# A change to a kernel

A Trainium2 kernel in raw Bass. Each change is traced through the code before it is run; then its result is given, and at the end why.

## The inputs

From the reference program:

~~~python
D_MODEL = 1024
BATCH = 1
SEQ = 512
DEPTH = 1
DEC_BATCH = 1
DEC_SEQ = 2048
PAST_LEN = 128
HEAD_DIM = 64
N_HEADS = 8
N_KV_HEADS = 2
ATTN_W = N_HEADS * HEAD_DIM
KV_W = N_KV_HEADS * HEAD_DIM
CONV_W = D_MODEL - ATTN_W
CONV_GROUPS = 8
CONV_K = 31
WINDOW = 128
BLOCK = 128
D_FF = 2816
FFN_CONV_K = 3
IN_W = ATTN_W + 2 * KV_W + 2 * CONV_W
NEG_INF = -1e30
kernel_name = "hymba_swa_conformer_convffn_encoder"
_drawn_inputs = setup_inputs
def setup_inputs(seed: int = 0) -> dict:
    key = jax.random.key(seed)
    ks = jax.random.split(key, 20)
    f32 = jnp.float32
    nrm = lambda k, shape, s: jax.random.normal(k, shape, dtype=f32) * s
    L = DEPTH
    return {
        "x_prompt": nrm(ks[0], (BATCH, SEQ, D_MODEL), 1.0),
        "x_sample": nrm(ks[1], (DEC_BATCH, DEC_SEQ, D_MODEL), 1.0),
        "norm1_g": 1.0 + nrm(ks[2], (L, D_MODEL), 0.02),
        "w_in": nrm(ks[3], (L, D_MODEL, IN_W), D_MODEL ** -0.5),
        "q_norm_g": 1.0 + nrm(ks[4], (L, HEAD_DIM), 0.02),
        "k_norm_g": 1.0 + nrm(ks[5], (L, HEAD_DIM), 0.02),
        "attn_sink": nrm(ks[6], (L, N_HEADS), 0.5),
        "conv_dw_w": nrm(ks[7], (L, CONV_K, CONV_W), CONV_K ** -0.5),
        "conv_dw_b": nrm(ks[8], (L, CONV_W), 0.02),
        "conv_ln_g": 1.0 + nrm(ks[9], (L, CONV_W), 0.02),
        "conv_ln_b": nrm(ks[10], (L, CONV_W), 0.02),
        "w_out": nrm(ks[11], (L, D_MODEL, D_MODEL), D_MODEL ** -0.5),
        "norm2_g": 1.0 + nrm(ks[12], (L, D_MODEL), 0.02),
        "ffn_w_gate": nrm(ks[13], (L, D_MODEL, D_FF), D_MODEL ** -0.5),
        "ffn_w_up": nrm(ks[14], (L, D_MODEL, D_FF), D_MODEL ** -0.5),
        "ffn_dw_w": nrm(ks[15], (L, FFN_CONV_K, D_FF), FFN_CONV_K ** -0.5),
        "ffn_dw_b": nrm(ks[16], (L, D_FF), 0.02),
        "ffn_w_down": nrm(ks[17], (L, D_FF, D_MODEL), D_FF ** -0.5),
    }
def setup_inputs(seed=0):
    import zlib
    import numpy as np
    out = dict(_drawn_inputs(seed))
    spreads = {}
    factors = {'norm1_g': 5.109,
     'q_norm_g': 8.0,
     'k_norm_g': 8.0,
     'attn_sink': 4.739,
     'conv_dw_b': 11.722,
     'conv_ln_g': 19.151,
     'conv_ln_b': 17.843,
     'norm2_g': 4.075,
     'ffn_dw_b': 5.963}
    for name, (base, spread) in spreads.items():
        noise = np.random.default_rng([zlib.crc32(name.encode()), seed]).standard_normal(out[name].shape)
        drawn = base * np.exp(spread * noise) if base else spread * noise
        out[name] = __import__('jax').numpy.asarray(drawn.astype(out[name].dtype))
    for name, factor in factors.items():
        out[name] = (out[name] * factor).astype(out[name].dtype)
    return out
~~~

## The kernel

This version passes the check below. Parts that the changes do not touch are left out, as marked.

~~~python
from contextlib import ExitStack
import numpy as np
import concourse.bass as bass
from concourse import mybir
F32 = mybir.dt.float32
F32R = mybir.dt.float32r
ALU = mybir.AluOpType
ACT = mybir.ActivationFunctionType
P = 128
D_MODEL = 1024
PROMPT, SAMPLE = 512, 2048
TOKENS = PROMPT + SAMPLE
HEADS, KV_HEADS, HEAD_DIM = 8, 2, 64
GROUP = HEADS // KV_HEADS
ATTN_W = HEADS * HEAD_DIM
KV_W = KV_HEADS * HEAD_DIM
CONV_W = D_MODEL - ATTN_W
TAPS = 31
HALO = TAPS // 2
WINDOW = 128
D_FF = 2816
FFN_TAPS = 3
KT = D_MODEL // P
CT = CONV_W // P
FT = D_FF // P
AT = ATTN_W // P
TB = 512
CHUNKS = TOKENS // TB
BLOCKS = TB // P
# ... lines 30 to 34 left out
PIECES = 4
PK = KT // PIECES
PLAIN, PAIRS = 4, 1
TP = 406
TC = 2 * -(-(TOKENS + 1 - 2 * PAIRS * TP) // (2 * PLAIN))
OUT_COLS = TC * PLAIN + 2 * TP * PAIRS
PAD_COLS = OUT_COLS + 2
TH = TC + 2
# ... lines 43 to 48 stand in the diff
HALF = GU_TILES + D_TILES
RING = 4
AHEAD = 2
NEG = -1e30
PROMPT_U = PROMPT + 2 * HALO
U_COLS = PROMPT_U + SAMPLE + 2 * HALO
# ... lines 55 to 67 left out
SLOT = []
START = {}
for _p in PHASES:
    START[_p] = len(SLOT)
# ... lines 72 to 78 left out
SLOTS = len(SLOT)
AT_SLOT = {s: n for n, s in enumerate(SLOT)}
OUTPUT = {}
for _n, _s in enumerate(SLOT):
# ... lines 83 to 90 left out
WEIGHT = [s[2] + (PROJ if s[0] == "O" else 0) if s[0] in "AO" else None for s in SLOT]
STORES = [s[0] in "AO" and WEIGHT.index(WEIGHT[n]) == n for n, s in enumerate(SLOT)]
SPLIT = [s[0] not in "AO" or STORES[n] for n, s in enumerate(SLOT)]
SPLITS = [sum(SPLIT[:n + 1]) for n in range(SLOTS)]
# ... lines 95 to 101 stand in the diff
    first = n == 0 and c in (0, 1)
    last = n == BLOCKS - 1 and c in (0, CHUNKS - 1)
# ... lines 104 to 116 left out
PE_SIDE = {n: [] for n in range(SLOTS + 1)}
ACT_SIDE = {n: [] for n in range(SLOTS + 1)}
DVE_SIDE = {n: [] for n in range(SLOTS + 1)}
POOL_SIDE = {n: [] for n in range(SLOTS + 1)}
# ... lines 121 to 125 left out
for _c in range(CHUNKS):
    _b = AT_SLOT["A", _c, 0]
    if _c + 1 < CHUNKS:
        for _f, _t in ((2, 0), (4, 2)):
# ... lines 130 to 140 left out
    ACT_SIDE[_b + 7].append(("qk_root", _c))
    ACT_SIDE[_b + 8].append(("v_out", _c))
    DVE_SIDE[_b + 8].append(("qk_inverse", _c))
    ACT_SIDE[_b + 9].append(("qk_high", _c))
# ... lines 145 to 153 stand in the diff
    ACT_SIDE[_n1].append(("norm2", _c))
    for _k in range(KT):
        DVE_SIDE[_n2[_k]].append(("norm2", _c, _k))
        POOL_SIDE[_n2[_k]].append(("norm2", _c, _k))
for _c in range(CHUNKS):
# ... lines 159 to 165 stand in the diff
    DVE_SIDE[_l + _at[3]].append(("ln_add2", _c, 0))
    ACT_SIDE[_l + _at[4]].append(("ln_square", _c, 1))
    DVE_SIDE[_l + _at[5]].append(("ln_add2", _c, 1))
    PE_SIDE[_l + _at[5]].append(("ln_var", _c))
# ... lines 170 to 175 left out
for _N in range(BLOCKS * CHUNKS):
    _c, _n, _ks = block_of(_N)
    _b = block_slot(_N)
    if _n == 0:
        POOL_SIDE[_b - 2].append(("load_kv", _c))
# ... lines 181 to 189 stand in the diff
        ACT_SIDE[_b + _t + 2].append(("exp", _N, _t))
    DVE_SIDE[_b + 6].append(("denom", _N))
    for _g in range(KV_HEADS):
        ACT_SIDE[_b + 6 + _g].append(("normalise", _N, _g))
# ... lines 194 to 209 left out
for _c in range(CHUNKS):
    _f, _l = CONV_AT[_c]
# ... lines 212 to 214 left out
    for _pair, (_x, _y) in enumerate(((_f, _mid - 1), (_mid + 2, _l))):
# ... lines 216 to 218 left out
        POOL_SIDE[_x - 2].append(("load_window", _c, _pair))
        for _i in range(_y - _x + 1):
            CONV_OPS_AT[_x + _i] = (_at + _done[_i], _at + _done[_i + 1])
# ... lines 222 to 228 stand in the diff
PICK_COLS = QUAD + KV_HEADS
C_PICK = 2 * P
# ... lines 231 to 244 left out
KH = KT // 2
ROW_PAIRS = FT // 2
GROUPS = 2 * ROW_PAIRS
# ... lines 248 to 250 left out
B_OF = {1: "B11", 2: "B21", 3: "B22", 4: "T4", 5: "T1", 6: "T2", 7: "T3"}
# ... lines 252 to 255 left out
HI_RING, DOWN_RING = 5, 4
LEAD = 3
def down_parts(F):
    return 4 * len(PASSES[F])
PROD = []
for _q in range(PAIRS):
# ... lines 262 to 269 left out
                PROD += [("D", _q, PASS_OF[_i - 1], _j) for _j in range(down_parts(PASS_OF[_i - 1]))]
            PROD += [("P", _q, _g, _p) for _p in (2, 3, 7)]
# ... lines 272 to 278 stand in the diff
DOWN_AT = {k: d for d, k in enumerate(DOWNS)}
ALL_GROUPS = GROUPS * PAIRS
def at(gi, p):
    return AT_PROD["P", gi // GROUPS, gi % GROUPS, p]
# ... lines 283 to 286 left out
def ends_pass(gi):
    return PROD[at(gi, 4) + 1][0] == "D"
SP_AT = {k: [] for k in range(PRODS + 1)}
ACT_AT = {k: [] for k in range(PRODS + 4)}
DVE_AT = {k: [] for k in range(PRODS + 4)}
for _gi in range(ALL_GROUPS):
    for _e, _p in enumerate((1, 5, 6)):
        ACT_AT[at(_gi, _p) + 1].append(("copy", _gi, _e))
# ... lines 295 to 301 stand in the diff
    for _i, _s in enumerate(SUM_ORDER):
        DVE_AT[_b + _i].append(("sum", _gi, _s))
_t = -LEAD
FIRST_SPLITS = 0
for _k in range(PRODS):
    _t = max(_t, _k - (1 if PROD[_k][0] == "D" and PROD[_k][3] >= DOWN_RING else LEAD))
# ... lines 308 to 312 left out
for _gi in range(ALL_GROUPS):
    for _x, _p in enumerate((2, 3, 7, 4)):
        _t = at(_gi, _p) + 1
        if _gi % 2 == 0:
            ACT_AT[_t].append(("tap0", _gi, _x))
        elif _x < 3 or not ends_pass(_gi):
            DVE_AT[_t].append(("product", _gi, _x))
            ACT_AT[_t].append(("mid_high", _gi, _x))
for _gi in range(ALL_GROUPS):
    for _x, _p in enumerate((2, 3, 7, 4)):
        _t = at(_gi, _p) + 1
# ... lines 324 to 331 stand in the diff
    for _a, _k in (("A11", at(_gi - 2, 1)), ("A12", at(_gi - 2, 2)), ("A22", at(max(_gi - 3, 0), 4)), ("A21", at(_gi - 2, 7))):
        SP_AT[max(_k, at(_gi - 2, 1)) + 1].append(("weights", _gi, _a))
for _d in range(DOWN_RING, len(DOWNS)):
    SP_AT[DOWNS[_d - DOWN_RING] + 1].append(("down", _d))
for _q in range(PAIRS):
    if _q > 0:
        _g = GROUPS * _q - 1
        for _b, _p in (("B11", 1), ("B21", 2), ("B22", 3), ("B12", 7)):
            SP_AT[at(_g, _p) + 1].append(("window", _q, _b))
        _n = at(GROUPS * _q, 1)
        for _i, _t in enumerate(("T1", "T2", "T3", "T4")):
            DVE_AT[_n - 6 + _i].append(("window_sum", _q, _t))
        for _i, _b in enumerate(B_ORDER):
# ... lines 345 to 347 left out
        for _i, _b in enumerate(B_ORDER[5:]):
# ... lines 349 to 366 left out
def out_bank(e):
    return e % 3 if e < A_OUTPUTS else (e - A_OUTPUTS + A_OUTPUTS % 3) % 4
# ... lines 369 to 373 left out
def encoder_layer(nc, x, x_tok, w_in, w_out, w_ffn, w_down, w_pass, params, consts, y):
    with ExitStack() as ctx:
# ... lines 376 to 381 left out
        cat_d = dram("cat_scratch", (CHUNKS, 2, P, KT, TB))
        x2_d = dram("x2_scratch", (KT, P, PAD_COLS))
        h2_d = dram("h2_scratch", (KT, P, PAD_COLS))
# ... lines 385 to 389 left out
        def sem(name):
            return ctx.enter_context(nc.semaphore(name))
        bank = [ctx.enter_context(nc.psum_tensor(f"bank{i}", [P, 512], F32)) for i in range(8)]
        A_MISC, SCORE, TRANS, SHARE = 3, (4, 5), (4, 5, 6), 7
        par = sb("par", [P, PARAM_COLS])
        ones = sb("ones", [P, P])
        ident = sb("ident", [P, P])
        eps = sb("eps", [P, 2])
# ... lines 398 to 401 left out
        t_rt = pair("t_rt", [P, BLOCKS])
# ... lines 403 to 407 left out
        def run(offset, *specs):
            got = []
            for name, shape, dt in specs:
                size = 4 * int(np.prod(shape[1:]))
                assert offset + size <= place_end, (name, offset + size, place_end)
                got.append(nc.alloc_sbuf_tensor_at(name, shape, dt, offset=base0 + offset))
                offset += -(-size // 32) * 32
            return got
        WT = 4 * KT * P
        wboth = [run(2 * WT * i, (f"weights{i}", [P, 2, KT, P], F32R))[0] for i in range(RING)]
        wlo, whi = [t[:, 0] for t in wboth], [t[:, 1] for t in wboth]
# ... lines 419 to 426 left out
        R_HW = R_SM + 2 * up(4 * TH) + 2 * up(4 * TC)
        R_SIDE = R_HW + 2 * up(4 * KT * TH)
# ... lines 429 to 441 left out
        h_hi, h_lo = [h_hi0, h_hi1], [h_lo0, h_lo1]
# ... lines 443 to 445 left out
        qk_all, q_inv, q_root, v_raw, rs1, vb, pick, spread, q_sq0, q_sq1 = run(
# ... lines 447 to 452 left out
        s0, s1, q0, q1, kw, vw, bias, win0, win1, cc, ln_acc, ln_st, ln_a, ln_b, zeros, ah, al, qt_hi, kw_hi = run(
# ... lines 454 to 458 left out
            ("attn_hi", [P, AT, P], F32), ("attn_lo", [P, AT, P], F32), ("qt_hi", [P, AT, P], F32R),
            ("kw_hi", [P, TB + 2 * P], F32R))
        q_sq = [q_sq0, q_sq1, *sig, ub[0]]
        Q_AT = R_SIDE + 2 * 4 * GROUP * BAND
# ... lines 463 to 471 stand in the diff
        e_at = [R_D + 4 * B_BYTES + E_BYTES * i for i in range(3)]
        w_at = [R_HW + W_BYTES * i for i in range(13)] + [W_BYTES * i for i in range(5 + HI_RING)] +             [R_SIDE + 8 * B_BYTES + V_BYTES]
# ... lines 474 to 517 left out
        s_set = sem("constants_set")
        s_zst = sem("pads_stored")
        s_rw = [sem(f"weight_loaded{i}") for i in range(RING)]
        s_whi = sem("weight_hi_ready")
        s_wlo = sem("weight_lo_ready")
        s_wst = [sem(f"weight_stored{i}") for i in range(RING)]
        s_used = sem("weight_used")
        s_dn = sem("down_output_ready")
        s_const = sem("tables_loaded")
        s_x0 = [sem(f"first_x_loaded{p}") for p in range(PIECES)]
        s_x0q = sem("first_x_squared")
        s_x0a = sem("first_x_added")
# ... lines 530 to 540 left out
        s_hhi = sem("h_hi_ready")
        s_hlo = sem("h_lo_ready")
# ... lines 543 to 545 left out
        s_qrt = sem("qk_root_ready")
# ... lines 547 to 549 left out
        s_qsp = sem("qk_scale_spread")
        s_qn = sem("qk_normed")
# ... lines 552 to 558 stand in the diff
        s_ust = [sem(f"glu_stored{i}") for i in range(CT)]
        s_win = [sem(f"conv_window_loaded{i}") for i in range(2)]
        s_cv = sem("conv_step_done")
        s_l = {k: sem(f"ln_{k}") for k in ("added", "sum", "mean", "centred", "squared", "sq_added", "var", "log",
                                           "scale", "scaled", "swish", "hi", "lo")}
        s_lst = [sem(f"ln_stored{i}") for i in range(2)]
        s_shared = sem("shared_bank_read")
# ... lines 566 to 583 left out
        s_ast = sem("attention_stored")
        s_cat = sem("cat_loaded")
# ... lines 586 to 621 left out
        def y_outputs(k):
            q, F, j = PROD[k][1:]
            per = 4 // (2 * len(PASSES[F]))
            return [(2 * KT * (len(PASSES) * q + F) + 2 * o + i, o, 1 - i)
                    for o in range(per * j, per * (j + 1)) for i in range(2)]
# ... lines 627 to 636 left out
        def _(sp):
# ... lines 638 to 655 left out
            def load_xt(c, b):
# ... lines 657 to 659 left out
                else:
                    sp.wait_ge(s_hlo, PIECES)
                    sp.wait_ge(s_x0q, PIECES)
                sp.dma_start(xt[B % 2][:], x_tok[BLOCKS * c + b]).then_inc(s_xt[B % 2], 16)
            def load_xs(c, p):
                X = PIECES * (c - 1) + p
                sp.wait_ge(s_hlo, PIECES + max(X - 1, 0))
# ... lines 667 to 683 stand in the diff
                    sp.wait_ge(s_h2st, x2_stores(c - 1))
                else:
                    sp.wait_ge(s_hlo, PIECES * CHUNKS)
                    sp.wait_ge(s_tsq, BLOCKS * (CHUNKS - 1))
                for o in range(KT):
                    sp.dma_start(x2[:, o, :], x[:, o, TB * c:TB * (c + 1)]).then_inc(s_xb[o], 16)
# ... lines 690 to 761 left out
            sp.dma_start(ident[:], consts[:, P:2 * P]).then_inc(s_const, 16)
            sp.dma_start(spread_raw[:], consts[:, C_SPREAD:C_BIAS]).then_inc(s_const, 16)
            sp.dma_start(bias[:], consts[:, C_BIAS:C_SLOPE]).then_inc(s_const, 16)
# ... lines 765 to 784 stand in the diff
                        load_xt(c, 0)
                        load_xt(c, 1)
# ... lines 787 to 796 left out
                if s[0] == "D" and s[2] == 1 and s[1] + 1 < PLAIN and 1 <= s[3] < 1 + PIECES:
                    load_window(s[1] + 1, s[3] - 1)
                if s[0] == "G" and s[2] == 0 and s[4] == 1 and 1 <= s[3] < 1 + KT:
# ... lines 800 to 806 stand in the diff
                    load_pair_window(0, PAIR_LOADS[n])
                if n == LAST + GU_TILES:
# ... lines 809 to 825 left out
        def _(pool):
            def store_weight(n):
                pool.wait_ge(s_wlo, SPLITS[n])
                pool.dma_start(split_d[WEIGHT[n]], wboth[n % RING][:].bitcast(F32)).then_inc(s_wst[n % RING], 16)
            def store_qk(c, m):
                pool.wait_ge(s_qn, NORMED * c + m + 1)
                dst = k_d if m == 0 else q_d[m - 1]
                pool.dma_start(dst[:, TB * c:TB * (c + 1)], qk[m]).then_inc(s_qst[m], 16)
            def store_u(c, j):
# ... lines 835 to 846 stand in the diff
                for i in range(2):
                    j = 2 * pair_ + i
                    pool.wait_ge(s_ust[j], 16 * (c + 1 if c in (0, CHUNKS - 1) else c + 2))
                    pool.dma_start(win[i][:], u_d[j, :, u_window(c):u_window(c) + TB + 2 * HALO]).then_inc(s_win[i], 16)
            def load_kv(c):
                if c > 0:
                    pool.wait_ge(s_qk, GROUP * BLOCKS * c)
                    pool.wait_ge(s_pv, BLOCKS * c)
# ... lines 855 to 862 left out
            def load_q(c, n):
# ... lines 864 to 870 left out
            def store_attn(c, n):
                N = BLOCKS * c + n
                pool.wait_ge(s_ahi, N + 1)
                pool.dma_start(cat_d[c, 0, :, 0:AT, P * n:P * (n + 1)], ah[:]).then_inc(s_ast, 16)
# ... lines 875 to 884 stand in the diff
            def store_h2(c, k):
                pool.wait_ge(s_h2, KT * c + k + 1)
                pool.dma_start(h2_d[k, :, padded(c):padded(c) + TB], x2[:, k, :]).then_inc(s_h2st, 16)
# ... lines 888 to 936 left out
        def _(act):
            def weight_high(n):
                act.wait_ge(s_rw[n % RING], 16 * (n // RING + 1))
                if n >= RING:
                    act.wait_ge(s_used, n - RING + 1)
                    if STORES[n - RING]:
                        act.wait_ge(s_wst[n % RING], 16 * STORED[n - RING])
                nc.scalar.activation(whi[n % RING], wraw[n % RING][:], ACT.Copy).then_inc(s_whi, 1)
# ... lines 945 to 951 left out
            def token_root(c):
                act.wait_ge(s_tsq, BLOCKS * c)
# ... lines 954 to 957 left out
            def scale_copy(c):
                act.wait_ge(s_nst, c)
                if c > 1:
# ... lines 961 to 971 stand in the diff
                    hi = nc.scalar.activation(h_hi[0][:, k, :], x0[:, k, :], ACT.Copy, scale=col("g1", k))
                hi.then_inc(s_hhi, 1)
            def first_scale():
# ... lines 975 to 978 left out
                nc.scalar.activation(rs0[:], rs0[:], ACT.Exp, scale=-0.5).then_inc(s_rs1, 1)
# ... lines 980 to 1009 left out
            def qk_high(c):
                act.wait_ge(s_qri, c + 1)
                nc.scalar.activation(q_hi[:], q_inv[:], ACT.Copy).then_inc(s_qis, 1)
            def v_copy(c):
# ... lines 1014 to 1016 left out
                nc.scalar.activation(v_raw[:], bank[out_bank(OUTPUT["A", c, F_V])][:], ACT.Copy).then_inc(s_vr, 1)
            def v_out(c):
# ... lines 1019 to 1025 stand in the diff
                if CT * c + j >= 2:
                    act.wait_ge(s_u, CT * c + j - 1)
# ... lines 1028 to 1041 left out
            def attn_q_high(N):
# ... lines 1043 to 1098 left out
            def ln_scale(c):
                act.wait_ge(s_l["var"], c + 1)
                act.wait_ge(s_l["centred"], c + 1)
                nc.scalar.activation(ln_st[:], bank[SHARE][:], ACT.Ln, bias=eps[:, 1:2],
                                     scale=1.0 / CONV_W).then_inc(s_shared, 1)
                act.wait_ge(s_shared, SHARED["ln_var", c])
                nc.scalar.activation(ln_st[:], ln_st[:], ACT.Exp, scale=-0.5).then_inc(s_l["scale"], 1)
            def ln_swish(c, j):
# ... lines 1107 to 1119 stand in the diff
                if o >= 2:
                    act.wait_ge(s_n2a, (KT - 1) * c + max(o - 2, 1))
                elif c > 0:
                    act.wait_ge(s_n2a, (KT - 1) * c)
                nc.scalar.activation(sq[o % 2][:], x2[:, o, :], ACT.Square).then_inc(s_x2q, 1)
# ... lines 1125 to 1210 left out
            def pair_mid_high(gi, x):
# ... lines 1212 to 1215 left out
                act.wait_ge(s_m, H_PLAIN + 4 * u + x + 1)
                if F > 0 or q > 0:
# ... lines 1218 to 1231 stand in the diff
                before = SLOT[n - 1] if n > 0 else (None,)
                now = SLOT[n] if n < SLOTS else (None,)
# ... lines 1234 to 1244 left out
                elif before[0] == "G":
                    w, h, i, s = before[1:]
                    if s == 0:
# ... lines 1248 to 1254 stand in the diff
                if before[0] == "O":
                    x2_square(before[1], before[2])
                if now[0] == "D" and now[2] == 1 and now[1] + 1 < PLAIN and 3 <= now[3] < 3 + PIECES:
# ... lines 1258 to 1317 left out
        def _(dve):
            def weight_low(n):
                dve.wait_ge(s_whi, SPLITS[n])
                nc.vector.tensor_tensor(wlo[n % RING], wraw[n % RING][:], whi[n % RING].bitcast(F32), ALU.subtract) \
                  .then_inc(s_wlo, 1)
# ... lines 1323 to 1327 left out
            def norm_h(c, p):
# ... lines 1329 to 1331 left out
                for i in range(PK):
                    t = xs[X % 2][:, i, :]
                    nc.vector.scalar_tensor_tensor(t, t, col("g1", PK * p + i), rs1[:], ALU.mult, ALU.mult).then_inc(s_hf, 1)
            def h_low(c, p):
                X = PIECES * (c - 1) + p
                dve.wait_ge(s_hhi, PIECES * c + p + 1)
                part = slice(PK * p, PK * (p + 1))
                nc.vector.tensor_tensor(h_lo[c % 2][:, part, :], xs[X % 2][:], h_hi[c % 2][:, part, :].bitcast(F32),
                                        ALU.subtract).then_inc(s_hlo, 1)
            def first_add(p):
# ... lines 1342 to 1348 stand in the diff
            def first_low(p):
                dve.wait_ge(s_hhi, p + 1)
                for k in range(PK * p, PK * (p + 1)):
                    lo = nc.vector.scalar_tensor_tensor(h_lo[0][:, k, :], x0[:, k, :], col("g1", k),
                                                        h_hi[0][:, k, :].bitcast(F32), ALU.mult, ALU.subtract)
                lo.then_inc(s_hlo, 1)
# ... lines 1355 to 1430 left out
            def ln_add_squares(c, half):
# ... lines 1432 to 1435 left out
                else:
                    for i, t in enumerate((ln_a, ln_b)):
                        dve.wait_ge(s_l["sq_added"], n + i + 1)
                        nc.vector.tensor_tensor(ln_acc[:], ln_acc[:], t[:], ALU.add).then_inc(s_l["sq_added"], 1)
            def ln_apply(c):
                dve.wait_ge(s_l["scale"], c + 1)
                nc.vector.tensor_tensor(cc[:], cc[:], ln_st[:].rearrange("p (o n) -> p o n", o=1)
# ... lines 1443 to 1451 stand in the diff
                cols = slice(P * n0, P * n1)
                src = qk[0] if c == 0 else kw[:, cols]
                nc.vector.tensor_tensor(kw_lo[:, cols], src, kw_hi[:, cols].bitcast(F32), ALU.subtract).then_inc(s_alq, 1)
            def attn_q_low(N):
                dve.wait_ge(s_ahq, splits_before(N) + 1)
                src = qk_all[:, 1:NORMED, 0:P] if N == 0 else qt[N % 2][:]
                nc.vector.tensor_tensor(qt_lo[N % 2][:], src, qt_hi[:].bitcast(F32), ALU.subtract).then_inc(s_alq, 1)
            def add_bias(N, t):
# ... lines 1460 to 1465 left out
                at = slice(KV_HEADS * t, KV_HEADS * (t + 1))
# ... lines 1467 to 1494 left out
                nc.vector.tensor_tensor(x2[:, o, :], bank[out_bank(OUTPUT["O", c, o])][:], x2[:, o, :], ALU.add) \
# ... lines 1496 to 1617 left out
            def pair_mid_low(gi, x):
# ... lines 1619 to 1622 left out
                dve.wait_ge(s_mhi, H_PLAIN + 4 * u + x + 1)
                nc.vector.tensor_tensor(mid2[:, f, 1, w, :], v_buf[x][:], mid2[:, f, 0, w, :].bitcast(F32), ALU.subtract) \
# ... lines 1625 to 1632 stand in the diff
                        dve.wait_ge(s_y, Y_PLAIN + n - 2 * KT + 1)
                    nc.vector.tensor_tensor(yb2[i][:, o, :], bank[BANK_Y[n % 4]][:, 0:TP], yb2[i][:, o, :], ALU.add) \
                      .then_inc(s_y, 1)
            nc.vector.memset(zeros[:], 0.0).then_inc(s_set, 1)
            nc.vector.memset(eps[:, 0:1], 1e-6).then_inc(s_set, 1)
            nc.vector.memset(eps[:, 1:2], 1e-5).then_inc(s_set, 1)
            nc.vector.memset(ones[:], 1.0).then_inc(s_set, 1)
            dve.wait_ge(s_par, 16)
            first_low(0)
# ... lines 1642 to 1649 stand in the diff
                                    slope[:, AT + HEADS:AT + 2 * HEADS], ALU.mult).then_inc(s_set, 1)
            dve.wait_ge(s_set, 6)
            for n in range(SLOTS + 1):
# ... lines 1653 to 1667 left out
                        mid_product(w, h, i)
                elif before[0] == "D":
# ... lines 1670 to 1676 stand in the diff
                if before[0] == "O" and before[2] >= 1:
                    norm2_add(before[1], before[2])
                if now[0] == "D" and now[2] == 1 and now[1] + 1 < PLAIN and 3 <= now[3] < 3 + PIECES:
# ... lines 1680 to 1750 left out
        def _(pe):
# ... lines 1752 to 1782 left out
            def project(n, c, f):
                e = OUTPUT["A", c, f]
                bank_free(e)
                weight_ready(n)
                out = bank[out_bank(e)]
                hi, lo, a, b = h_hi[c % 2], h_lo[c % 2], whi[n % RING], wlo[n % RING]
                for k in range(KT):
                    if f == 0 and k % PK == 0:
                        pe.wait_ge(s_hlo, PIECES * c + k // PK + 1)
                    for i, (l, r) in enumerate(((a, hi), (a, lo), (b, hi))):
# ... lines 1793 to 1798 stand in the diff
                weight_ready(n)
                if o == 0:
                    pe.wait_ge(s_cat, 64 * (c + 1))
                out = bank[out_bank(e)]
                a, b = whi[n % RING], wlo[n % RING]
                for k in range(KT):
                    for i, (l, r) in enumerate(((a, cat_hi), (a, cat_lo), (b, cat_hi))):
                        mm = nc.tensor.matmul(out[:], l[:, k, :], r[:, k, :],
                                              start=(k == 0 and i == 0), stop=(k == KT - 1 and i == 2))
                mm.then_inc(s_used, 1)
            def gate_up(n, w, h, i, s):
# ... lines 1810 to 1816 left out
                for k in range(KT):
                    for j, (l, r) in enumerate(((a, hw_hi), (a, hw_lo), (b, hw_hi))):
                        mm = nc.tensor.matmul(out, l[:, k, :], r[:, k, 1:TC + 1] if s else r[:, k, :],
# ... lines 1820 to 1839 left out
            def spread_scale(c):
# ... lines 1841 to 1843 left out
                for b in range(BLOCKS):
                    mm = nc.tensor.matmul(out[:, P * b:P * (b + 1)], t_rs[c % 2][:, b:b + 1].to_broadcast([P, P]),
# ... lines 1846 to 1850 left out
            def qk_sum(c):
# ... lines 1852 to 1856 left out
                for m in (1, 2, 3, 4, 0):
                    quad = slice(norm_row(m) // QUAD * QUAD, norm_row(m) // QUAD * QUAD + QUAD)
                    ahead = KV_HEADS - norm_row(m) % QUAD
                    mm = nc.tensor.matmul(bank[A_MISC][quad, :], pick[:, ahead:ahead + QUAD], q_sq[m][:], start=(m > 0),
                                          stop=(m != 1))
# ... lines 1862 to 1870 stand in the diff
                pe.wait_ge(s_qis, 2 * c + 2)
# ... lines 1872 to 1878 stand in the diff
                    mm = nc.tensor.matmul(bank[A_MISC][:], spread[:, P * m:P * (m + 1)], r[:],
                                          start=(i == 0), stop=(i == 1))
                mm.then_inc(s_qsp, 1)
            def scores(N, t):
# ... lines 1883 to 1888 left out
                for i, (q, k) in enumerate(parts):
                    for g in range(KV_HEADS):
                        rows = slice(HEAD_DIM * g, HEAD_DIM * (g + 1))
                        mm = nc.tensor.matmul(bank[SCORE[g]][:, P * ks[0]:P * (ks[-1] + 1)], q[rows, t, :],
# ... lines 1893 to 1922 left out
                nc.tensor.matmul(bank[SHARE][:], ones[:], ln_acc[:], start=True, stop=True).then_inc(s_l["var"], 1)
# ... lines 1924 to 1927 left out
            def pair_product(k, q, g, p):
# ... lines 1929 to 1950 left out
                hi, lo = b_hi[B_OF[p]], b_lo[B_OF[p]]
                for t in range(KH):
                    for j, (l, r) in enumerate(((a, hi), (a, lo), (b, hi))):
                        mm = nc.tensor.matmul(out, l[:, t, :], r[:, t, cols], start=(p in (1, 2, 5) and t == 0 and j == 0),
                                              stop=(t == KH - 1 and j == 2), skip_group_check=(p in (3, 4, 6, 7)))
                mm.then_inc(s_used, 1)
            def pair_down(k, q, F, j):
# ... lines 1958 to 1961 left out
                for n, o, i in y_outputs(k):
                    if j == 0:
                        pe.wait_ge(s_mlo, H_PLAIN + 4 * u + (3 if i == 1 else 4))
                    if n >= 4:
                        pe.wait_ge(s_y, Y_PLAIN + n - 3)
                    for t in range(deep):
                        for z, (l, part) in enumerate(((a, 0), (a, 1), (b, 0))):
# ... lines 1969 to 1982 stand in the diff
                    out_project(n, s[1], s[2])
# ... lines 1984 to 2083 left out
~~~

## The check

Each version is built for the chip and then run in the instruction-level simulator with its race detector on. The run must end, and the outputs must be finite and agree with the reference within bounds. A version can fail by a data race, a semaphore race, a deadlock, NaN or inf, wrong values, a read of memory that it has not written, or a refusal by the build. The simulator fills memory that was never written with NaN and refuses most reads of bytes that still belong to an earlier tile.

## Change 1, to the kernel above

~~~diff
--- before.py
+++ after.py
@@ -43,6 +43,7 @@
 TQ = TP + 2
 PAD_SPANS = ((0, 1), (1 + PROMPT, 1), (2 + TOKENS, PAD_COLS - TOKENS - 2))
 ZERO_STORES = 4 + 2 * len(PAD_SPANS)
+EDGES_AT, PADS_AT = 4, 31
 FH = FT // 2
 GU_TILES = 2 * FH
 D_TILES = KT * FH // KT
@@ -95,7 +96,9 @@
 STORED = [sum(STORES[n % RING:n + 1:RING]) for n in range(SLOTS)]
 ATTN_AT = {0: (16, 10), 1: (59, 10), 2: (103, 20), 3: (178, 20), 4: (252, 20)}
 CONV_AT = {0: (12, 47), 1: (58, 96), 2: (108, 165), 3: (181, 240), 4: (256, 312)}
-LN_STEPS = {c: (1, 1, 2, 2, 3, 3, 4, 4, 5) if c < 2 else (1, 2, 3, 4, 5, 6, 7, 8, 9) for c in CONV_AT}
+LN_SUM = {c: 1 if c == 1 else 0 for c in CONV_AT}
+LN_STEPS = {c: tuple(LN_SUM[c] + i for i in ((1, 1, 2, 2, 3, 3, 4, 4, 5) if c < 2 else (1, 2, 3, 4, 5, 6, 7, 8, 9)))
+            for c in CONV_AT}
 LN_AT = {c: CONV_AT[c][1] + 1 for c in CONV_AT}
 PAIR_OPS = 2 * TAPS
 def kts(c, n):
@@ -145,9 +148,9 @@
     DVE_SIDE[_b + 9].append(("qk_low", _c))
     POOL_SIDE[_b + 9].append(("v_store", _c))
     for _m in range(NORMED):
-        PE_SIDE[_b + 9 + _m].append(("qk_spread", _c, _m))
-        DVE_SIDE[_b + 10 + _m].append(("qk_norm", _c, _m))
-        POOL_SIDE[_b + 11 + _m].append(("qk_store", _c, _m))
+        PE_SIDE[_b + 10 + _m].append(("qk_spread", _c, _m))
+        DVE_SIDE[_b + 11 + _m].append(("qk_norm", _c, _m))
+        POOL_SIDE[_b + 12 + _m].append(("qk_store", _c, _m))
 for _c in range(CHUNKS):
     _a, _n1, _n2 = norm2_slots(_c)
     PE_SIDE[_a].append(("norm2", _c))
@@ -159,7 +162,7 @@
     _l = LN_AT[_c]
     _at = LN_STEPS[_c]
     DVE_SIDE[_l].append(("ln_add", _c))
-    PE_SIDE[_l].append(("ln_sum", _c))
+    PE_SIDE[_l + LN_SUM[_c]].append(("ln_sum", _c))
     ACT_SIDE[_l + _at[0]].append(("ln_mean", _c))
     DVE_SIDE[_l + _at[1]].append(("ln_centre", _c))
     ACT_SIDE[_l + _at[2]].append(("ln_square", _c, 0))
@@ -181,9 +184,9 @@
         ACT_SIDE[_b - (2 if _c == 0 else 1)].append(("k_high", _c))
         DVE_SIDE[_b - (2 if _c == 0 else 1)].append(("k_low", _c))
     if _N > 0:
-        POOL_SIDE[_b - 3].append(("load_q", _c, _n))
-    ACT_SIDE[_b - 1].append(("attn_q_high", _N))
-    DVE_SIDE[_b - 1].append(("attn_q_low", _N))
+        POOL_SIDE[_b - 4].append(("load_q", _c, _n))
+    ACT_SIDE[_b - (2 if _n else 1)].append(("attn_q_high", _N))
+    DVE_SIDE[_b - (2 if _n else 1)].append(("attn_q_low", _N))
     for _t in range(GROUP):
         PE_SIDE[_b + _t].append(("scores", _N, _t))
         DVE_SIDE[_b + _t + 1].append(("bias", _N, _t))
@@ -222,7 +225,7 @@
 SHARED = {}
 for _n in range(SLOTS):
     for _t in PE_SIDE[_n]:
-        if _t[0] in ("norm1", "norm2", "ln_sum", "ln_var", "values"):
+        if _t[0] in ("norm1", "v_transpose", "norm2", "ln_sum", "ln_var", "values"):
             SHARED[_t] = len(SHARED)
 SHARED = {k: v + 1 for k, v in SHARED.items()}
 QUAD = P // AT
@@ -272,7 +275,7 @@
     PROD.append(("P", _q, GROUPS - 1, 4))
     PROD += [("D", _q, len(PASSES) - 1, _j) for _j in range(down_parts(len(PASSES) - 1))]
 PRODS = len(PROD)
-Y_PLAIN, H_PLAIN = 2 * KT * PLAIN, FT * PLAIN
+Y_PLAIN, H_PLAIN, DN_PLAIN = 2 * KT * PLAIN, FT * PLAIN, 2 * (KT - 1) * PLAIN
 TILES_IN = [len(range(i, SLOTS, RING)) for i in range(RING)]
 AT_PROD = {p: k for k, p in enumerate(PROD)}
 DOWNS = [k for k, p in enumerate(PROD) if p[0] == "D"]
@@ -295,7 +298,7 @@
     for _x, _p in enumerate((2, 3, 7)):
         DVE_AT[at(_gi, _p) + 1].append(("add", _gi, _x))
     if ends_pass(_gi):
-        DVE_AT[at(_gi, 4) + 1].append(("product", _gi, 3))
+        DVE_AT[at(_gi, 4) + 1] += [("mid_low", _gi, 2), ("product", _gi, 3), ("mid_low", _gi, 3)]
         ACT_AT[at(_gi, 4) + 1].append(("mid_high", _gi, 3))
 for _gi in range(1, ALL_GROUPS):
     _b = at(_gi - 1, 2) - 2
@@ -324,8 +327,8 @@
         if _gi % 2 == 0:
             DVE_AT[_t + 1].append(("taps", _gi, _x))
             ACT_AT[_t + 2].append(("swish", _gi, _x))
-        else:
-            DVE_AT[_t + (0 if _x == 3 and ends_pass(_gi) else 1)].append(("mid_low", _gi, _x))
+        elif _x < 2 or not ends_pass(_gi):
+            DVE_AT[_t + 1].append(("mid_low", _gi, _x))
 for _k in DOWNS:
     DVE_AT[_k + 1].append(("y_add", _k))
 for _gi in range(2, ALL_GROUPS):
@@ -463,9 +466,11 @@
         *qt_lo, kw_lo = run(Q_AT, ("qt0_lo", [P, AT, P], F32R), ("qt1_lo", [P, AT, P], F32R), ("kw_lo", [P, TB + 2 * P], F32R))
         S, qt, win = [s0, s1], [q0, q1], [win0, win1]
         sq, n2_acc, n2_rs = [ln_a, ln_b], ln_acc, ln_st
+        ln_out = [(ln_a, ln_b), (ln_acc, ln_st)]
         spread_raw, = run(R_SIDE + 2 * 4 * GROUP * BAND + 2 * 4 * AT * P, ("spread_raw", [P, NORMED * P], F32))
         x0, = run(R_X, ("x0", [P, KT, TB], F32))
-        x0_sq, x0_acc, rs0 = run(R_SIDE, ("x0_sq", [P, PK, TB], F32), ("x0_acc", [P, PK, TB], F32), ("rs0", [P, TB], F32))
+        x0_sq1, x0_acc, rs0 = run(R_SIDE, ("x0_sq1", [P, PK, TB], F32), ("x0_acc", [P, PK, TB], F32), ("rs0", [P, TB], F32))
+        x0_sq = [x0_acc, x0_sq1, cc[:, 0:PK, :], cc[:, PK:2 * PK, :]]
         B_BYTES, E_BYTES, V_BYTES, W_BYTES, Y_BYTES = up(4 * KH * TQ), up(4 * TQ), up(4 * TP), 4 * KH * P, up(4 * KT * TP)
         M_BYTES = up(4 * 4 * 2 * 2 * TP)
         b_at = [R_D + B_BYTES * i for i in range(4)] + [R_SIDE + B_BYTES * i for i in range(8)]
@@ -552,7 +557,6 @@
         s_qst = [sem(f"qk_stored{m}") for m in range(NORMED)]
         s_vr = sem("v_copied")
         s_vt = sem("v_transposed")
-        s_v = sem("v_ready")
         s_vst = sem("v_stored")
         s_sig = sem("glu_sigmoid_ready")
         s_u = sem("glu_ready")
@@ -667,17 +671,19 @@
                 if X < 2:
                     sp.wait_ge(s_x0q, PIECES)
                 sp.dma_start(xs[X % 2][:], x[:, PK * p:PK * (p + 1), TB * c:TB * (c + 1)]).then_inc(s_xs[X % 2], 16)
-            def load_cat(c):
+            def load_cat(c, half):
                 if c == 0:
                     sp.wait_ge(s_used, AT_SLOT["A", CHUNKS - 1, 0])
                 else:
                     sp.wait_ge(s_used, START["O", c - 1] + KT)
-                sp.wait_ge(s_ast, 32 * BLOCKS * (c + 1))
-                for i in range(2):
-                    sp.wait_ge(s_lst[i], 16 * CT * (c + 1))
+                if half == 0:
+                    sp.wait_ge(s_ast, 32 * BLOCKS * (c + 1))
+                else:
+                    for i in range(2):
+                        sp.wait_ge(s_lst[i], 16 * CT * (c + 1))
+                a, b = ((0, AT), (AT, KT))[half]
                 for i, t in enumerate((cat_hi, cat_lo)):
-                    for a, b in ((0, AT), (AT, KT)):
-                        sp.dma_start(t[:, a:b, :].bitcast(F32), cat_d[c, i, :, a:b, :]).then_inc(s_cat, 16)
+                    sp.dma_start(t[:, a:b, :].bitcast(F32), cat_d[c, i, :, a:b, :]).then_inc(s_cat, 16)
             def load_residual(c):
                 sp.wait_ge(s_used, START["O", c])
                 if c > 0:
@@ -765,20 +771,28 @@
             sp.dma_start(slope[:], consts[:, C_SLOPE:C_COLS]).then_inc(s_const, 16)
             load_weight(2)
             load_weight(3)
-            sp.wait_ge(s_set, 1)
             u_v = u_d.rearrange("j p n -> p j n")
-            for edge in (0, PROMPT_U - HALO, PROMPT_U, U_COLS - HALO):
-                sp.dma_start(u_v[:, :, edge:edge + HALO],
+            edges = (0, PROMPT_U - HALO, PROMPT_U, U_COLS - HALO)
+            pads = [(d.rearrange("k p n -> p k n"), a, w) for d in (x2_d, h2_d) for a, w in PAD_SPANS]
+            def store_edge(i):
+                if i == 0:
+                    sp.wait_ge(s_set, 1)
+                sp.dma_start(u_v[:, :, edges[i]:edges[i] + HALO],
                              zeros[:, 0:CT * HALO].rearrange("p (j n) -> p j n", j=CT)).then_inc(s_zst, 16)
-            for d in (x2_d, h2_d):
-                dv = d.rearrange("k p n -> p k n")
-                for a, n in PAD_SPANS:
-                    sp.dma_start(dv[:, :, a:a + n], zeros[:, 0:KT * n].rearrange("p (k n) -> p k n", k=KT),
-                                 allow_slow_non_contiguous=True).then_inc(s_zst, 16)
+            def store_pad(i):
+                if i == 0:
+                    sp.wait_ge(s_zst, 16 * len(edges))
+                dv, a, w = pads[i]
+                sp.dma_start(dv[:, :, a:a + w], zeros[:, 0:KT * w].rearrange("p (k n) -> p k n", k=KT),
+                             allow_slow_non_contiguous=True).then_inc(s_zst, 16)
             for n in range(SLOTS):
                 s = SLOT[n]
                 if n + RING < SLOTS:
                     load_weight(n + RING)
+                if EDGES_AT <= n < EDGES_AT + len(edges):
+                    store_edge(n - EDGES_AT)
+                if PADS_AT <= n < PADS_AT + len(pads):
+                    store_pad(n - PADS_AT)
                 if s[0] == "A" and s[1] + 1 < CHUNKS:
                     c, f = s[1] + 1, s[2]
                     if f == 0:
@@ -800,7 +814,9 @@
                     load_y(s[1], s[3] - 1)
                 for c in range(CHUNKS):
                     if n == START["O", c] - 4:
-                        load_cat(c)
+                        load_cat(c, 1)
+                    if n == START["O", c] - 3:
+                        load_cat(c, 0)
                     if n + 1 == START["O", c]:
                         load_residual(c)
                 if n in PAIR_LOADS:
@@ -835,12 +851,12 @@
                 pool.wait_ge(s_u, CT * c + j + 1)
                 pool.dma_start(u_d[j, :, u_column(c):u_column(c) + TB], ub[j % 2][:]).then_inc(s_ust[j], 16)
             def store_v(c):
-                pool.wait_ge(s_v, c + 1)
+                pool.wait_ge(s_shared, SHARED["v_transpose", c])
                 pool.dma_start(v_d[BLOCKS * c:BLOCKS * (c + 1)].rearrange("n p d -> p n d"),
                                vb[:].rearrange("p (n d) -> p n d", n=BLOCKS)).then_inc(s_vst, 16)
             def load_conv_window(c, pair_):
                 if c == 0 and pair_ == 0:
-                    pool.wait_ge(s_zst, 16 * ZERO_STORES)
+                    pool.wait_ge(s_zst, 16 * 4)
                 ops = PAIR_OPS * (2 * c + pair_)
                 if ops > 0:
                     pool.wait_ge(s_cv, ops)
@@ -875,10 +891,11 @@
                 pool.wait_ge(s_shared, SHARED["values", N])
                 pool.dma_start(cat_d[c, 1, :, 0:AT, P * n:P * (n + 1)], al[:]).then_inc(s_ast, 16)
             def store_ln(c, j):
+                hi, lo = ln_out[j % 2]
                 pool.wait_ge(s_l["hi"], CT * c + j + 1)
-                pool.dma_start(cat_d[c, 0, :, AT + j, :], ln_a[:]).then_inc(s_lst[0], 16)
+                pool.dma_start(cat_d[c, 0, :, AT + j, :], hi[:]).then_inc(s_lst[j % 2], 16)
                 pool.wait_ge(s_l["lo"], CT * c + j + 1)
-                pool.dma_start(cat_d[c, 1, :, AT + j, :], ln_b[:]).then_inc(s_lst[1], 16)
+                pool.dma_start(cat_d[c, 1, :, AT + j, :], lo[:]).then_inc(s_lst[j % 2], 16)
             def store_x2(c, o):
                 pool.wait_ge(s_x2, KT * c + o + 1)
                 pool.dma_start(x2_d[o, :, padded(c):padded(c) + TB], x2[:, o, :]).then_inc(s_x2st, 16)
@@ -961,11 +978,7 @@
                     act.wait_ge(s_hf, KT * (c - 1))
                 nc.scalar.activation(rs1[:], bank[SHARE][:], ACT.Copy).then_inc(s_shared, 1)
             def first_squares(p):
-                act.wait_ge(s_x0[p], 16)
-                if p > 1:
-                    act.wait_ge(s_x0a, p - 1)
-                dst = x0_sq if p > 0 else x0_acc
-                nc.scalar.activation(dst[:], x0[:, PK * p:PK * (p + 1), :], ACT.Square).then_inc(s_x0q, 1)
+                nc.scalar.activation(x0_sq[p][:], x0[:, PK * p:PK * (p + 1), :], ACT.Square).then_inc(s_x0q, 1)
             def first_high(p):
                 act.wait_ge(s_x0[p], 16)
                 for k in range(PK * p, PK * (p + 1)):
@@ -1019,7 +1032,7 @@
                 act.wait_ge(s_vt, c + 1)
                 if c > 0:
                     act.wait_ge(s_vst, 16 * c)
-                nc.scalar.activation(vb[:], bank[A_MISC][:], ACT.Copy).then_inc(s_v, 1)
+                nc.scalar.activation(vb[:], bank[SHARE][:], ACT.Copy).then_inc(s_shared, 1)
             def sigmoid(c, j):
                 f = F_GLU + 2 * j
                 act.wait_ge(s_used, AT_SLOT["A", c, f] + 1)
@@ -1107,13 +1120,14 @@
                 act.wait_ge(s_l["scaled"], c + 1)
                 nc.scalar.activation(cc[:, j, :], cc[:, j, :], ACT.Silu, bias=col("ln_b", j),
                                      scale=col("ln_g", j)).then_inc(s_l["swish"], 1)
-                if j > 0:
-                    act.wait_ge(s_lst[0], 16 * (CT * c + j))
-                    act.wait_ge(s_l["lo"], CT * c + j)
+                if j >= 2:
+                    act.wait_ge(s_lst[j % 2], 16 * CT * c + 32 * (j // 2))
+                    act.wait_ge(s_l["lo"], CT * c + j - 1)
                 else:
                     act.wait_ge(s_l["sq_added"], (CT - 1) * (c + 1))
+                    act.wait_ge(s_l["var"], c + 1)
                 act.wait_ge(s_l["swish"], CT * c + j + 1)
-                nc.scalar.activation(ln_a[:].bitcast(F32R), cc[:, j, :], ACT.Copy).then_inc(s_l["hi"], 1)
+                nc.scalar.activation(ln_out[j % 2][0][:].bitcast(F32R), cc[:, j, :], ACT.Copy).then_inc(s_l["hi"], 1)
             def x2_square(c, o):
                 n = KT * c + o
                 act.wait_ge(s_x2, n + 1)
@@ -1218,14 +1232,17 @@
                     act.wait_ge(s_used, SLOTS + down_done(q - (F == 0), F - 1 if F > 0 else len(PASSES) - 1) + 1)
                 nc.scalar.activation(mid2[:, 2 * (i - PASSES[F][0]) + row, 0, w, :], v_buf[x][:], ACT.Copy).then_inc(s_mhi, 1)
             act.wait_ge(s_set, 4)
+            nc.scalar.activation(t_rt[1][:, 0:1], eps[:, 0:1], ACT.Copy)
             act.wait_ge(s_par, 16)
             first_high(0)
             weight_high(0)
-            first_squares(0)
             for p in range(1, PIECES):
                 first_high(p)
+            weight_high(1)
+            weight_high(2)
+            for p in range(PIECES):
                 first_squares(p)
-            weight_high(1)
+            weight_high(3)
             act.wait_ge(s_const, 16 * 5)
             nc.scalar.activation(spread[:], spread_raw[:], ACT.Copy).then_inc(s_sprd, 1)
             for n in range(SLOTS + 1):
@@ -1248,7 +1265,7 @@
                         gate_copy(w, h, i)
                     else:
                         swish(w, h, i)
-                if n + AHEAD < SLOTS and SPLIT[n + AHEAD]:
+                if RING <= n + AHEAD < SLOTS and SPLIT[n + AHEAD]:
                     weight_high(n + AHEAD)
                 if before[0] == "G" and before[4] == 1:
                     mid_high(*before[1:4])
@@ -1342,7 +1359,7 @@
                 dve.wait_ge(s_x0q, p + 1)
                 if p > 1:
                     dve.wait_ge(s_x0a, p - 1)
-                nc.vector.tensor_tensor(x0_acc[:], x0_acc[:], x0_sq[:], ALU.add).then_inc(s_x0a, 1)
+                nc.vector.tensor_tensor(x0_acc[:], x0_acc[:], x0_sq[p][:], ALU.add).then_inc(s_x0a, 1)
                 if p == PIECES - 1:
                     dve.wait_ge(s_x0a, PIECES - 1)
                     nc.vector.tensor_tensor(x0_acc[:, 0, :], x0_acc[:, 0, :], x0_acc[:, 1, :], ALU.add).then_inc(s_x0a, 1)
@@ -1443,9 +1460,10 @@
                                         .to_broadcast([P, CT, TB]), ALU.mult).then_inc(s_l["scaled"], 1)
             def ln_low(c, j):
                 dve.wait_ge(s_l["hi"], CT * c + j + 1)
-                if j > 0:
-                    dve.wait_ge(s_lst[1], 16 * (CT * c + j))
-                nc.vector.tensor_tensor(ln_b[:].bitcast(F32R), cc[:, j, :], ln_a[:], ALU.subtract).then_inc(s_l["lo"], 1)
+                hi, lo = ln_out[j % 2]
+                if j >= 2:
+                    dve.wait_ge(s_lst[j % 2], 16 * CT * c + 32 * (j // 2))
+                nc.vector.tensor_tensor(lo[:].bitcast(F32R), cc[:, j, :], hi[:], ALU.subtract).then_inc(s_l["lo"], 1)
             def k_low(c):
                 dve.wait_ge(s_ahq, splits_before(BLOCKS * c))
                 n0, n1 = band_blocks(c)
@@ -1625,8 +1643,11 @@
                   .then_inc(s_mlo, 1)
             def pair_y_add(k):
                 q, F = PROD[k][1:3]
-                dve.wait_ge(s_used, SLOTS + k + 1)
-                for n, o, i in y_outputs(k):
+                for z, (n, o, i) in enumerate(y_outputs(k)):
+                    if z == len(y_outputs(k)) - 1:
+                        dve.wait_ge(s_used, SLOTS + k + 1)
+                    else:
+                        dve.wait_ge(s_dn, DN_PLAIN + n + 1 - DOWN_AT[k])
                     if F == 0:
                         dve.wait_ge(s_yl[i], 16 * (PLAIN + q + 1))
                     else:
@@ -1642,8 +1663,11 @@
             weight_low(0)
             for p in range(1, PIECES):
                 first_low(p)
+            weight_low(1)
+            weight_low(2)
+            for p in range(1, PIECES):
                 first_add(p)
-            weight_low(1)
+            weight_low(3)
             dve.wait_ge(s_const, 16 * 5)
             nc.vector.tensor_scalar(qg[:], slope[:, 0:AT], col("q_g"), None, ALU.mult).then_inc(s_set, 1)
             nc.vector.tensor_tensor(sinks[:], par[:, PARAM_AT["sink"]:PARAM_AT["sink"] + HEADS],
@@ -1670,7 +1694,7 @@
                     for o in range(KT):
                         if d_tile(before[1], before[2], o) == n - 1:
                             y_add(before[1], before[2], o)
-                if n + AHEAD < SLOTS and SPLIT[n + AHEAD]:
+                if RING <= n + AHEAD < SLOTS and SPLIT[n + AHEAD]:
                     weight_low(n + AHEAD)
                 if before[0] == "G" and before[4] == 1:
                     mid_low(*before[1:4])
@@ -1793,6 +1817,24 @@
                         mm = nc.tensor.matmul(out[:], l[:, k, :], r[:, k, :],
                                               start=(k == 0 and i == 0), stop=(k == KT - 1 and i == 2))
                 mm.then_inc(s_used, 1)
+            def first_project():
+                out = bank[out_bank(0)]
+                order = [(x, p) for p, x in ((0, "hh"), (0, "hl"), (0, "lh"), (1, "hh"), (1, "lh"), (2, "hh"), (1, "hl"),
+                                             (2, "lh"), (3, "hh"), (3, "lh"), (2, "hl"), (3, "hl"))]
+                for i, (x, p) in enumerate(order):
+                    if i == 0:
+                        pe.wait_ge(s_whi, 1)
+                    if x == "lh":
+                        pe.wait_ge(s_wlo, 1)
+                    if x == "hh":
+                        pe.wait_ge(s_hhi, p + 1)
+                    elif x == "hl":
+                        pe.wait_ge(s_hlo, p + 1)
+                    l, r = wlo[0] if x == "lh" else whi[0], h_lo[0] if x == "hl" else h_hi[0]
+                    for k in range(PK * p, PK * (p + 1)):
+                        mm = nc.tensor.matmul(out[:], l[:, k, :], r[:, k, :], start=(i == 0 and k == PK * p),
+                                              stop=(i == len(order) - 1 and k == PK * (p + 1) - 1))
+                mm.then_inc(s_used, 1)
             def out_project(n, c, o):
                 e = OUTPUT["O", c, o]
                 bank_free(e)
@@ -1862,9 +1904,9 @@
                 mm.then_inc(s_qss, 1)
             def transpose_v(c):
                 pe.wait_ge(s_vr, c + 1)
-                pe.wait_ge(s_qrt, c + 1)
+                pe.wait_ge(s_shared, SHARED["v_transpose", c] - 1)
                 for b in range(BLOCKS):
-                    mm = nc.tensor.transpose(bank[A_MISC][:, P * b:P * (b + 1)], v_raw[:, P * b:P * (b + 1)], ident[:])
+                    mm = nc.tensor.transpose(bank[SHARE][:, P * b:P * (b + 1)], v_raw[:, P * b:P * (b + 1)], ident[:])
                 mm.then_inc(s_vt, 1)
             def qk_spread(c, m):
                 M = NORMED * c + m
@@ -1872,7 +1914,7 @@
                 if c == 0 and m == 0:
                     pe.wait_ge(s_sprd, 1)
                 if m == 0:
-                    pe.wait_ge(s_v, c + 1)
+                    pe.wait_ge(s_qrt, c + 1)
                 else:
                     pe.wait_ge(s_qn, M)
                 for i, r in enumerate((q_hi, q_lo)):
@@ -1969,14 +2011,19 @@
                             mm = nc.tensor.matmul(bank[BANK_Y[n % 4]][:, 0:TP], l[:, (deep * o + t) % KH, :],
                                                   mid2[:, t, part, i, :], start=(t == 0 and z == 0),
                                                   stop=(t == deep - 1 and z == 2))
+                    if (n, o, i) != y_outputs(k)[-1]:
+                        mm.then_inc(s_dn, 1)
                 mm.then_inc(s_used, 1)
             pe.wait_ge(s_set, 4)
             for n in range(SLOTS):
                 s = SLOT[n]
                 if s[0] == "A":
                     c, f = s[1], s[2]
-                    project(n, c, f)
                     if n == 0:
+                        first_project()
+                    else:
+                        project(n, c, f)
+                    if n == 1:
                         first_sum()
                         pe.wait_ge(s_const, 16 * 5)
                 elif s[0] == "O":
~~~

### Trace

1. The hunks in order.
- Constants `EDGES_AT, PADS_AT` are added.
- `LN_SUM` shifts chunk 1's layer-norm schedule by one slot, and `ln_sum` follows it.
- `qk_spread`, `qk_norm` and `qk_store` move one slot later.
- `load_q` moves to b-4, and the q split to b-2 for n>0.
- `v_transpose` joins `SHARED`.
- `DN_PLAIN` is added.
- `mid_low` is reordered at the end of a pass.
- `ln_out` gives two output pairs, and `x0_sq` becomes four buffers, two of them in `cc`.
- `s_v` is removed.
- `load_cat` is split into halves.
- Edge and pad stores move into the slot loop, and the conv window waits for 64 instead of 160.
- `store_v` and `store_ln` get new semaphores.
- `first_squares` loses its waits.
- `v_out` reads bank SHARE.
- `ln_swish` and `ln_low` get new waits.
- A one-column Copy goes into `t_rt[1]`.
- The preambles split weights 0 to 3.
- `pair_y_add` waits on `s_dn`, with matching increments in `pair_down`.
- `first_project` is added, and `first_sum` runs after slot 1.

2. First squares. The removed wait `s_x0[p]` is replaced on the same queue: every `first_high(p)` waits for it before any square is issued. Destinations are p=0 `x0_acc`, p=1 `x0_sq1`, p=2 `cc[:,0:2]` and p=3 `cc[:,2:4]`. All are [P,2,512] and cc has CT=4 rows, so they fit. No buffer is written twice, so the old `s_x0a` wait has no job left. `first_add(p)` waits `s_x0q >= p+1`, then chains on `s_x0a`. Can `cc` overlap x0? Its offset is left out; `bias` and `zeros` sit on either side of it in the same run and are live from the start. Conv writes to cc begin at slot 12, well after the adds.

3. Weights. ACT issues splits 0,1,2,3 in order, DVE the same, and all four are first uses, so SPLITS is 1,2,3,4. The loop guard `RING <= n + AHEAD` resumes at n=2 with weight 4, so none is skipped or doubled. Weight 4 waits `s_used >= 1`, which `first_project` gives. DVE and ACT reach weight 3 after squares and adds that depend only on loads; no cycle.

4. `first_project`. The twelve entries cover hh, hl and lh for p=0..3 once each. Start is only at i=0,k=0 and stop at i=11,k=7. `s_whi` 1 precedes the first read, `s_wlo` 1 precedes lh of piece 0, and hl waits `s_hlo` p+1 each time. Bank 0 is fresh. Later projects of chunk 0 find `s_hlo` at 4 already waited. Does `first_sum` after slot 1 hang? `project(1)` needs weight 1, split in both preambles, and bank 1, which is fresh. Outputs 0 to 2 use banks 0 to 2, so nothing before `first_sum` needs its scale.

5. The V transpose in SHARE. PE waits `s_shared >= SHARED-1`, ACT copies after `s_vt` and adds one, and `store_v` waits for exactly that ordinal. The numbering follows `PE_SIDE` order, so bank 7 is handed over serially. `first_scale` precedes chunk 0's V copy, which DVE makes after waiting for `s_rs1` 2, and `s_vr` carries that to PE. Slots of the neighbouring norm1 and values tasks are left out. A_MISC now goes sum, root, spread: `s_qrt` guards `qk_spread(c,0)`, and each later m waits `s_qn`.

6. Shifted attention. For chunk 0, the norms run on DVE at slots 11 to 15 and `k_high` at 14 needs only m=0. At 15 DVE runs `qk_norm(0,4)` before `attn_q_low(0)`, since it is appended earlier, while ACT waits for it; PE's spread for m=4 is at 14. No cycle. Block 1 has b=26: load on Pool at 22 after stores at 12 to 16, split at 24, and scores of block 0 ended at 19. For n=0 the k then q split order is unchanged, so `splits_before` holds.

7. Layer norm outputs. Each `s_lst` gets 64 per chunk: 32 for j or j+1, 32 for j+2. For c=1, j=2 waits 64+32=96, meaning both stores of j=0; j=3 likewise on the other semaphore. Can hi of j=2 fill DVE's count early? ACT wrote that hi only after 96 was reached, so no. `s_l["lo"] >= CT*c+j-1` is lo of j-2. `ln_acc` as the hi for j=1 could hit PE's variance read; the added `s_l["var"]` closes that. `ln_st` is rewritten by DVE after `ln_apply`, ordered by `s_l["scaled"]` through ACT and then `s_l["hi"]`.

8. Who protects `ln_acc` and `ln_st` from their next writers while j=3 is still being stored? The norm2 adds follow `s_x2`, thus `out_project`, thus `s_cat >= 64(c+1)`, thus both `s_lst` at 64(c+1). If O(c) lies between LN(c) and LN(c+1), the next `ln_add` is ordered too; phases of 14 A slots per chunk, 8 O and 66 per FFN window, with O(0) inside chunk 4's A slots and each later O inside an FFN window, put O at 62,111,185,259,333 against LN at 48,97,166,241,313. The phase list is left out.

9. `load_cat`. Each half adds 32, both complete before `s_cat` 64(c+1), and both retain the reuse wait. Half 1 needs the LN stores and half 0 the attention stores, each covering what it reads.

10. Zero stores. Edges go out at slots 4 to 7, and `store_pad(0)` waits 64 before any pad increments, so Pool's wait for 64 means exactly the edges. Then who waits for all 160 before the FFN windows read pads? The removed line was the only printed one, and `load_window` on SP is left out. If it lacks its own wait, issue order on one DMA queue alone does not order reading `h2_d` column 0 after the pad store, because it is not completion. The printed code neither shows that fault nor excludes it.

11. Pair outputs. Plain D: 7 of 8 outputs end inside a tile, 14 per window, 56 total = DN_PLAIN. In the pair part every k has one output (its last) without `s_dn`, so after output n the count is 56+n+1-DOWN_AT[k]. With four outputs, k=0: 57,58,59, then s_used. The next k starts at n=4: 56+5-1=60. Correct. The banks rotate by n%4, with `s_y` guarding reuse.

12. `mid_low` at a pass end. Order is mid_low 2, product 3, mid_low 3. `mid_high` 2 needs product 2 at an earlier slot; `mid_high` 3 needs product 3, before mid_low 3. x=1 lands earlier, so `s_mlo` ordinals hold.

13. The Copy into `t_rt[1]` reads eps after `s_set >= 4` and is overwritten on the same engine by `token_root`, which first waits for `s_tsq`, raised by ACT instructions issued after the Copy.

14. Weighing. No printed fault is found. The riskiest new access is the reuse of `ln_acc` and `ln_st` as stored outputs, closed by `s_l["var"]` and the `s_cat` chain. The remaining doubts are the pad wait, which could be a data race, and the unseen SHARE slots, which would be a deadlock. The forecast is a pass.

Verdict before the run: it passes the check (chance of passing: 73 in 100).

### Result

The version passed the check. It also gave the right result on a Trainium2 chip.

## Why change 1 passed

A near version failed with a semaphore race:

~~~text
SemaphoreRace: Activation (I-2946) waits for semaphore $176 ln_stored0 >= 16, which can be met by Pool (I-1760) (incremented it to 16) and also by Pool (I-1768) (incremented it to 32): on hardware the wait may pass after either.
~~~

From that version to this one:

~~~diff
--- before.py
+++ after.py
@@ -894,7 +894,7 @@
                 hi, lo = ln_out[j % 2]
                 pool.wait_ge(s_l["hi"], CT * c + j + 1)
-                pool.dma_start(cat_d[c, 0, :, AT + j, :], hi[:]).then_inc(s_lst[0], 16)
+                pool.dma_start(cat_d[c, 0, :, AT + j, :], hi[:]).then_inc(s_lst[j % 2], 16)
                 pool.wait_ge(s_l["lo"], CT * c + j + 1)
-                pool.dma_start(cat_d[c, 1, :, AT + j, :], lo[:]).then_inc(s_lst[1], 16)
+                pool.dma_start(cat_d[c, 1, :, AT + j, :], lo[:]).then_inc(s_lst[j % 2], 16)
             def store_x2(c, o):
                 pool.wait_ge(s_x2, KT * c + o + 1)
@@ -1122,5 +1122,5 @@
                                      scale=col("ln_g", j)).then_inc(s_l["swish"], 1)
                 if j >= 2:
-                    act.wait_ge(s_lst[0], 16 * (CT * c + j - 1))
+                    act.wait_ge(s_lst[j % 2], 16 * CT * c + 32 * (j // 2))
                     act.wait_ge(s_l["lo"], CT * c + j - 1)
                 else:
@@ -1463,5 +1463,5 @@
                 hi, lo = ln_out[j % 2]
                 if j >= 2:
-                    dve.wait_ge(s_lst[1], 16 * (CT * c + j - 1))
+                    dve.wait_ge(s_lst[j % 2], 16 * CT * c + 32 * (j // 2))
                 nc.vector.tensor_tensor(lo[:].bitcast(F32R), cc[:, j, :], hi[:], ALU.subtract).then_inc(s_l["lo"], 1)
             def k_low(c):
~~~

The riskiest place is the reuse of the output pairs in `ln_swish` and `ln_low`. At c=0, j=2 ACT is about to overwrite `ln_a`, while both stores of j=0 and both of j=1 may be in flight.

In the near version `s_lst[0]` counted the hi stores of every j, and ACT waited for 16*(0+2-1) = 16. The hi stores of j=0 and j=1 can each supply that 16. They are likely I-1760 (to 16) and I-1768 (to 32) in the message; ACT is I-2946. A wait that either can meet does not prove that j=0's has left `ln_a`.

The passing version gives each pair its own semaphore with `s_lst[j % 2]` and waits for `16 * CT * c + 32 * (j // 2)`. At c=0, j=2 that is 32, exactly the hi and lo of j=0. The next increment, from hi of j=2, needs `s_l["hi"]`, which ACT raises only after this wait. At c=1 it is 64+32 = 96. DVE waits for the same value after `s_l["hi"]`, so it is already met.

The message fits the rule: an increment that a wait did not count, but that could also help to meet it, must be ordered after the wait or after the increments that it counted. The Trainium skill's DMA page agrees that two DMAs in flight on one semaphore can fill each other's count, and asks for one semaphore per in-flight slot.

The trace in hindsight. Step 7 decided it: "c=1, j=2 waits 64+32=96, meaning both stores of j=0", with later increments held behind that wait. It never asked what a semaphore shared between slots would do, which is the near version's fault.

Step 2 is false in "No buffer is written twice": `x0_acc` is written by the p=0 square and again by every `first_add`; only the squares have one destination each, and `s_x0q` with the `s_x0a` chain orders the adds. Steps 7 and 14 credit the added `s_l["var"]` wait with closing the hazard on `ln_acc`, but it was already closed: `ln_scale` waits for `s_l["var"]` at c+1 earlier on the same ACT queue, and `ln_swish` waits for `s_l["scaled"]`, which follows from it.

Steps 2, 5, 8 and 10 rested on left-out lines: the offset of `cc`, neighbouring bank 7 slots, the phase list and the pad wait. The pass settles the doubts of steps 10 and 14 for the checker, and the chip run gave right values; neither shows which unseen line waits for the pads.

To carry over. When a store buffer becomes two alternating buffers and the reuse wait is on the stores' own semaphore, check that this semaphore counts that buffer's last store, and that the wait equals the sum of all stores on that semaphore up to and including that one, with the next increment ordered behind the wait or behind the increments that it counted.
